# A change to a kernel

A Trainium2 kernel in raw Bass. Each change is traced through the code before it is run; then its result is given, and at the end why.

## The inputs

From the reference program:

~~~python
D_MODEL = 1024
BATCH = 1
SEQ = 2048
DEPTH = 1
MIX_WIDTH = D_MODEL
RET_WIDTH = MIX_WIDTH // 2
CONV_WIDTH = MIX_WIDTH - RET_WIDTH
RET_HEADS = 4
RET_HEAD_DIM = RET_WIDTH // RET_HEADS
CHUNK = 128
CONV_KERNEL = 31
MEM_LEN = 256
XATTN_HEADS = 4
XATTN_HEAD_DIM = D_MODEL // XATTN_HEADS
D_FF = 4 * D_MODEL
ROPE_THETA = 10000.0
EPS = 1e-6
IN_COLS = 4 * RET_WIDTH + 2 * CONV_WIDTH
kernel_name = "hybrid_retention_conformer_xattn_block"
_drawn_inputs = setup_inputs
def setup_inputs(seed: int = 0) -> dict:
    key = jax.random.key(seed)
    ks = jax.random.split(key, 24)
    f32 = jnp.float32
    def nrm(k, shape, scale):
        return jax.random.normal(k, shape, f32) * scale
    def gain(k, shape):
        return 1.0 + 0.05 * jax.random.normal(k, shape, f32)
    g0 = 1.0 - 2.0 ** (-5.0 - np.arange(RET_HEADS, dtype=np.float32))
    base_logit = jnp.asarray(np.log(g0) - np.log1p(-g0), f32)
    return {
        "x": jax.random.normal(ks[0], (BATCH, SEQ, D_MODEL), f32),
        "mem": jax.random.normal(ks[1], (BATCH, MEM_LEN, D_MODEL), f32),
        "positions": jnp.broadcast_to(jnp.arange(SEQ, dtype=jnp.int32), (BATCH, SEQ)),
        "mix_norm_w": gain(ks[2], (DEPTH, D_MODEL)),
        "w_in": nrm(ks[3], (DEPTH, D_MODEL, IN_COLS), D_MODEL ** -0.5),
        "ret_decay_f": base_logit[None] + 0.1 * jax.random.normal(ks[4], (DEPTH, RET_HEADS), f32),
        "ret_decay_b": base_logit[None] + 0.1 * jax.random.normal(ks[5], (DEPTH, RET_HEADS), f32),
        "ret_gn_w": gain(ks[6], (DEPTH, RET_WIDTH)),
        "ret_gn_b": nrm(ks[7], (DEPTH, RET_WIDTH), 0.02),
        "conv_w": nrm(ks[8], (DEPTH, CONV_KERNEL, 1, CONV_WIDTH), CONV_KERNEL ** -0.5),
        "conv_b": nrm(ks[9], (DEPTH, CONV_WIDTH), 0.02),
        "conv_ln_w": gain(ks[10], (DEPTH, CONV_WIDTH)),
        "conv_ln_b": nrm(ks[11], (DEPTH, CONV_WIDTH), 0.02),
        "w_out": nrm(ks[12], (DEPTH, MIX_WIDTH, D_MODEL), MIX_WIDTH ** -0.5),
        "xattn_norm_w": gain(ks[13], (DEPTH, D_MODEL)),
        "mem_norm_w": gain(ks[14], (DEPTH, D_MODEL)),
        "w_xq": nrm(ks[15], (DEPTH, D_MODEL, D_MODEL), D_MODEL ** -0.5),
        "w_xkv": nrm(ks[16], (DEPTH, D_MODEL, 2 * D_MODEL), D_MODEL ** -0.5),
        "w_xo": nrm(ks[17], (DEPTH, D_MODEL, D_MODEL), D_MODEL ** -0.5),
        "mlp_norm_w": gain(ks[18], (DEPTH, D_MODEL)),
        "w_ff1": nrm(ks[19], (DEPTH, D_MODEL, D_FF), D_MODEL ** -0.5),
        "w_ff2": nrm(ks[20], (DEPTH, D_FF, D_MODEL), D_FF ** -0.5),
        "final_norm_w": gain(ks[21], (D_MODEL,)),
    }
def setup_inputs(seed=0):
    import zlib
    import numpy as np
    out = dict(_drawn_inputs(seed))
    spreads = {}
    factors = {'ret_gn_w': 2.829,
     'ret_gn_b': 7.245,
     'conv_b': 3.812,
     'conv_ln_b': 6.903,
     'xattn_norm_w': 8.0,
     'mem_norm_w': 8.0,
     'mlp_norm_w': 6.601}
    for name, (base, spread) in spreads.items():
        noise = np.random.default_rng([zlib.crc32(name.encode()), seed]).standard_normal(out[name].shape)
        drawn = base * np.exp(spread * noise) if base else spread * noise
        out[name] = __import__('jax').numpy.asarray(drawn.astype(out[name].dtype))
    for name, factor in factors.items():
        out[name] = (out[name] * factor).astype(out[name].dtype)
    return out
~~~

## The kernel

This version passes the check below. Parts that the changes do not touch are left out, as marked.

~~~python
from contextlib import ExitStack
import numpy as np
import concourse.bass as bass
from concourse import mybir
F32 = mybir.dt.float32
F32R = mybir.dt.float32r
I32 = mybir.dt.int32
ALU = mybir.AluOpType
ACT = mybir.ActivationFunctionType
AX = mybir.AxisListType
P = 128
ROPE_THETA = 10000.0
# ... lines 13 to 15 left out
def build(nc, x, mem, positions, mix_norm_w, w_in, ret_decay_f, ret_decay_b, ret_gn_w, ret_gn_b,
          conv_w, conv_b, conv_ln_w, conv_ln_b, w_out, xattn_norm_w, mem_norm_w,
          w_xq, w_xkv, w_xo, mlp_norm_w, w_ff1, w_ff2, final_norm_w, rope_freq, out):
    S, D = x.shape[1], x.shape[2]
    M = mem.shape[1]
    KT = D // P
    NC = 512
    NS = S // NC
    HALF = S // 2
    NH = HALF // NC
    R = ret_gn_w.shape[1]
    CW = conv_b.shape[1]
    CT = CW // P
    TAPS = conv_w.shape[1]
    PAD = TAPS // 2
    HEADS = ret_decay_f.shape[1]
    HD = R // HEADS
    CH = S // P
# ... lines 34 to 44 left out
    GI, GP = {}, 0
# ... lines 46 to 66 left out
    G_HALF0 = HEADS * GP
# ... lines 68 to 81 left out
    wqk_d = nc.dram_tensor("wqk_d", [XH, 2, P, KT, M], F32).ap()
    vwo_d = nc.dram_tensor("vwo_d", [2, KT, P, D], F32).ap()
    tab_d = nc.dram_tensor("tab_d", [2, P, S], F32).ap()
    es = ExitStack()
    with es:
        def sem(name):
            return es.enter_context(nc.semaphore(name))
# ... lines 89 to 113 left out
        ps = es.enter_context(nc.psum_tensor("ps", [P, 8, NC], F32))
# ... lines 115 to 143 left out
        with ExitStack() as s2:
            def b2(name, shape=(P, S), dt=F32):
                return alloc(s2, name, list(shape), dt)
            qb_, qsb = b2("q_in"), b2("q_sw")
            st_b = b2("st_b", (P, CH, P))
            k_rot_b = b2("k_rot")
            q_rot_b = b2("q_rot")
            k_tok = b2("k_tok", (P, CH, P))
            q_f, q_b = b2("q_f"), b2("q_b")
            v_f, v_b = b2("v_f", (P, CH, P)), b2("v_b", (P, CH, P))
            st_f = b2("st_f", (P, CH, P))
            v_tok = b2("v_tok", (P, CH, P))
            sT = b2("sT", (P, CH, P))
# ... lines 157 to 160 left out
            xi_f, xi_b = b2("xi_f", (P, HEADS, P)), b2("xi_b", (P, HEADS, P))
            io_s = b2("io_s", (P, 2, P))
            b2("room", (P, 2, P))
            cos_t, sin_t = b2("cos_t"), b2("sin_t")
            vb = b2("v_in")
            kb_ = b2("k_in")
            b2("pad_room", (P, 2 * PAD + 2))
            cv_even, ksb = b2("cv_even", (P, CT, NC)), b2("k_sw")
# ... lines 169 to 173 left out
            yv, yr = b2("yv", (P, CH)), b2("yr", (P, CH))
        with ExitStack() as s3:
# ... lines 176 to 194 left out
            Y_AT = [0, 1, 2, 4, 3, 7, 6, 5]
            DOWN = (3, 2, 1, 0)
# ... lines 197 to 205 left out
        mm_done = sem("mm_done")
# ... lines 207 to 212 left out
        xt_mm, hi0, xt_free = sem("xt_mm"), sem("hi0"), sem("xt_free")
        pad_ok = sem("pad_ok")
        conv_step, acc_st = sem("conv_step"), sem("acc_st")
        st_st = [sem(f"st_st{n}") for n in range(NS)]
        kv_hi = sem("kv_hi")
        wt_hi, o_mm, m_mm = sem("wt_hi"), sem("o_mm"), sem("m_mm")
# ... lines 219 to 224 stand in the diff
            eng.wait_ge(bank_free, g + 1 + G0)
        def bank_left(eng, c, item, extra=0):
            g = place(c, item) + extra
            eng.wait_ge(proj_free[g % 4], PB * c + g // 4 + 1)
        def wait_alone(eng, which, value):
            eng.wait_ge(which, value)
            eng.sem_inc(passed, 1)
# ... lines 232 to 236 left out
        def start_at_one(eng, *semaphores):
            for which in semaphores:
                eng.sem_inc(which, 1)
        block = es.enter_context(nc.Block())
        l_q, l_qs, l_k, l_ks, l_v, l_g = (sem(n) for n in ("l_q", "l_qs", "l_k", "l_ks", "l_v", "l_g"))
        tab_in, tab, tab_sin, tab_st = (sem(n) for n in ("tab_in", "tab", "tab_sin", "tab_st"))
# ... lines 243 to 249 stand in the diff
        s_mm, s_ev, y_mm, y_sq = sem("s_mm"), sem("s_ev"), sem("y_mm"), sem("y_sq")
        y_red, y_std, y_rc, y_nrm, yt_mm = sem("y_red"), sem("y_std"), sem("y_rc"), sem("y_nrm"), sem("yt_mm")
        y_aff, y_out, y_st = sem("y_aff"), sem("y_out"), sem("y_st")
        c_in = [sem("c_in0"), sem("c_in1")]
        c_me, c_cen, c_sq, c_va, c_std, c_rc, c_mul, c_out, c_st = (
            sem(n) for n in ("c_me", "c_cen", "c_sq", "c_va", "c_std", "c_rc", "c_mul", "c_out", "c_st"))
# ... lines 256 to 270 left out
        def _(sp):
# ... lines 272 to 274 left out
            def load_x(n):
                for t in range(4):
                    at = n * NC + t * P
                    sp.dma_start(xt[n % 2][t][:, :], x[0, at:at + P, :]).then_inc(x_in[n % 2][t], 16)
# ... lines 279 to 285 left out
            def in_cols(c, name):
                return w_in[0, :, bass.ds((c + COL[name]) * P, P)]
            def first_values(c):
                columns(1, w_xkv[0, :, bass.ds((KT + 2 * c) * P, P)])
# ... lines 290 to 292 left out
            def proj_loads(c):
                if is_first(c):
                    split_of(c, "b")
                    columns(0, w_xkv[0, :, bass.ds((KT + 2 * c + 1) * P, P)])
# ... lines 297 to 304 left out
                    rows_of(1, w_xo[0, bass.ds(2 * c * P, P), :])
                else:
# ... lines 307 to 309 left out
                    columns(0, w_xkv[0, :, bass.ds((KT + 2 * c + 1) * P, P)])
# ... lines 311 to 313 left out
                    rows_of(1, w_xo[0, bass.ds(2 * c * P, P), :])
# ... lines 315 to 317 left out
                rows_of(0, w_xo[0, bass.ds((2 * c + 1) * P, P), :])
# ... lines 319 to 326 left out
                sp.wait_ge(mm_done, GP * c + GI["T0"] + 2)
# ... lines 328 to 334 left out
            sp.dma_start(dec[:, 0, :], ret_decay_f[0:1, :].to_broadcast([P, HEADS])).then_inc(dec_in, 16)
            sp.dma_start(dec[:, 1, :], ret_decay_b[0:1, :].to_broadcast([P, HEADS])).then_inc(dec_in, 16)
# ... lines 337 to 341 left out
            with sp.Fori(1, HEADS) as c:
                sp.wait_ge(mm_done, GP * (c - 1) + GI["T1"] + 2)
# ... lines 344 to 349 left out
            def load_k(h):
                sp.dma_start(kb_[:, :], proj_d[4 + h]).then_inc(l_k, 16)
            def load_ks(h):
                sp.dma_start(ksb[0:H2, :], proj_d[4 + h, H2:P]).then_inc(l_ks, 16)
                sp.dma_start(ksb[H2:P, :], proj_d[4 + h, 0:H2]).then_inc(l_ks, 16)
            def load_v(h):
                sp.dma_start(vb[:, :], proj_d[8 + h]).then_inc(l_v, 16)
            def load_q(h):
                sp.dma_start(qb_[:, :], proj_d[h]).then_inc(l_q, 16)
                sp.dma_start(qsb[0:H2, :], proj_d[h, H2:P]).then_inc(l_qs, 16)
                sp.dma_start(qsb[H2:P, :], proj_d[h, 0:H2]).then_inc(l_qs, 16)
# ... lines 361 to 371 left out
            sp.wait_ge(mm_done, GP * (HEADS - 1) + GI["K1"] + 1)
            sp.dma_start(sin_t[:, :], tab_d[0]).then_inc(l_sin, 16)
            sp.dma_start(cos_t[:, :], tab_d[1]).then_inc(l_cos, 16)
# ... lines 375 to 380 left out
            sp.wait_ge(mm_done, G_HALF0)
# ... lines 382 to 391 left out
            sp.wait_ge(k_rot, 1)
# ... lines 393 to 396 left out
            sp.wait_ge(q_rot, 1)
# ... lines 398 to 402 left out
            for h in range(HEADS):
                if h + 2 < HEADS:
                    sp.wait_ge(k_rot, h + 2)
                    load_k(h + 2)
                    load_ks(h + 2)
                    sp.wait_ge(q_rot, h + 2)
# ... lines 409 to 411 left out
                if h + 1 == HEADS:
                    sp.wait_ge(q_rot, HEADS)
                    sp.wait_ge(y_st, 16 * (HEADS - 1))
                    for k in Y_ORDER[:KT - 1]:
                        if k == 4:
                            sp.wait_ge(c_st, 16 * 2)
                        if k == 5:
                            sp.wait_ge(s_mm, 4 * HEADS)
                        if k == 7:
                            sp.wait_ge(y_mm, 4 * HEADS)
                        sp.dma_start(y_stage[:, Y_AT[k], :, :].rearrange("p a b -> p (a b)"), y_d[k, :, 0:HALF]).then_inc(y_in[k], 16)
                sp.wait_ge(y_out, 4 * (h + 1))
                n = NH if h + 1 == HEADS else 0
                sp.dma_start(y_d[h, :, n * NC:S], y_b[:, n:NS, :].rearrange("p a b -> p (a b)")).then_inc(y_st, 16)
# ... lines 426 to 435 left out
            for h in range(2):
# ... lines 437 to 450 left out
                def load_keys(hh):
                    for part in range(2):
                        sp.dma_start(REGION[hh % 2][part][:, :, :, :].rearrange("p s k m -> p (s k m)").bitcast(F32),
                                     wqk_d[hh, part].rearrange("p k m -> p (k m)")).then_inc(qk_in[hh % 2], 16)
# ... lines 455 to 462 left out
                sp.wait_ge(mm_done, G + G_XO)
# ... lines 464 to 471 left out
                for i in range(2, KT // 2):
                    for s in range(2):
                        sp.wait_ge(mm_done, G + G_XO + 4 * (i - 2) + (4 if i == 2 else 2 * s + 2))
                        load_values(i, s)
                sp.wait_ge(mm_done, G + G_XO + 12)
                with sp.Fori(0, FG) as g:
# ... lines 478 to 481 left out
                    with sp.Fori(0, KT // 2) as i:
                        for s in range(2):
                            load_weights(J + J_FF + 16 * g + KT + 2 * i + s, s,
                                         w_ff2[0, bass.ds(g * D, D), bass.ds((2 * i + s) * P, P)])
        @block.gpsimd
        def _(pool):
# ... lines 488 to 496 left out
            def split_weights(j, full, slot, used, which=mm_done):
                pool.wait_ge(w_full[slot], full)
                if used is not None:
                    wait_alone(pool, which, used)
                pool.tensor_scalar(whi[:, slot, :, :], wraw[:, slot, :, :], 1.0, 0.0, ALU.mult, ALU.add).then_inc(w_hi, 1)
# ... lines 502 to 504 left out
            def proj_split(c, name, used, which=mm_done):
# ... lines 506 to 535 left out
            with pool.Fori(1, HEADS) as c:
# ... lines 537 to 540 left out
            def swapped_k(h):
                pool.wait_ge(l_ks, 32 * h + 32)
                pool.tensor_tensor(ksb[:, :], ksb[:, :], sin_t[:, :], ALU.mult).then_inc(p_ks, 1)
            def swapped_q(h):
                pool.wait_ge(l_qs, 32 * h + 32)
                pool.tensor_tensor(qsb[:, :], qsb[:, :], sin_t[:, :], ALU.mult).then_inc(p_qs, 1)
            def straight_k(h):
                pool.wait_ge(l_k, 16 * h + 16)
                pool.tensor_tensor(kb_[:, :], kb_[:, :], cos_t[:, :], ALU.mult).then_inc(p_kc, 1)
            def straight_q(h):
# ... lines 551 to 564 stand in the diff
                        pool.wait_ge(l_g, 16 * h + 16)
                    pool.wait_ge(y_aff, 4 * h + j + 1)
                    dst = y_stage[:, Y_AT[HEADS - 1], i, :] if h == HEADS - 1 and i < NH else y_b[:, i, :]
# ... lines 568 to 584 stand in the diff
                    gated(h - 1)
                if h + 1 < HEADS:
                    straight_q(h + 1)
                    swapped_q(h + 1)
                    decayed_q(h + 1)
                if h + 2 < HEADS:
                    straight_k(h + 2)
                    swapped_k(h + 2)
                elif h + 2 == HEADS:
                    for s in range(2):
                        split_weights(J_HALF0 + s, 16 * FILLS * HEADS + 16, s, G_HALF0)
            gated(HEADS - 1)
            leave_phase(pool)
            for h in range(2):
                J = J_HALF0 + J_PER_HALF * h
                G = G_HALF0 + G_PER_HALF * h
# ... lines 601 to 604 left out
                with pool.Fori(1, KT // 2) as i:
                    for s in range(2):
                        split_weights(J + 2 * i + s, L + 16 * i, s, G + 4 * i + 2 * s - 2)
                with pool.Fori(0, FG) as g:
                    with pool.Fori(0, KT // 2) as i:
# ... lines 610 to 612 left out
                    with pool.Fori(0, KT // 2) as i:
# ... lines 614 to 617 left out
        def _(pe):
            def gemm(bank, slot, hi, lo, n, before=None, order=range(KT), block=None, whi=whi, wlo=wlo, behind=None):
                o = ps[:, bank, 0:n]
                if block is not None:
                    pe.wait_ge(w_hi, block + 1)
                for k in order:
                    if before is not None:
# ... lines 625 to 627 left out
                if block is not None:
                    pe.wait_ge(w_ready, block + 3)
                for k in order:
                    last = nc.tensor.matmul(o, wlo[:, slot, k, :], hi(k), start=False, stop=(k == order[-1]))
                    if behind is not None:
                        behind(k)
                last.then_inc(mm_done, 1)
# ... lines 635 to 657 left out
            def projections(c):
# ... lines 659 to 670 left out
                def values_out(r):
# ... lines 672 to 674 left out
                    if r == 0:
                        pe.wait_ge(pre_lo, 1 + 8 * c)
# ... lines 677 to 688 left out
                def query_rows(r):
                    slot, g = SLOT[f"Q{r}"], GI[f"T{r}"]
                    pe.wait_ge(w_full[slot], 16 * FILLS * c + 16 * NTH[f"Q{r}"] + 16)
                    for half in range(2):
# ... lines 693 to 695 left out
                        tr.then_inc(mm_done, 1)
                def keys_in(r):
# ... lines 698 to 701 left out
                    for k in range(KT):
                        if r == 0 and k % 2 == 0:
                            pe.wait_ge(pre_lo, 1 + 8 * c + k // 2 + 1)
# ... lines 705 to 742 left out
                for item in ORDER_0[2 * NS:] if is_first(c) else ORDER:
# ... lines 744 to 746 left out
                    elif kind == "O":
                        values_out(n)
                    elif kind == "T":
                        query_rows(n)
                    elif kind == "M":
# ... lines 752 to 755 left out
            with pe.Fori(1, HEADS) as c:
# ... lines 757 to 760 left out
            def value_tokens(h):
                pe.wait_ge(l_v, 16 * h + 16)
                for j in range(4):
                    if h == 0:
                        pe.wait_ge(proj_free[j], PB * HEADS)
                    else:
                        pe.wait_ge(kt_ev, 4 * h + min(j + 3, 4))
                        if j >= 2:
                            pe.wait_ge(vt_ev, 4 * h + j - 1)
                    for c in range(4):
                        cc = 4 * j + c
                        last = pe.transpose(ps[:, token_bank(h, j, 0), c * P:(c + 1) * P], vb[:, cc * P:(cc + 1) * P], ident[:, :])
                    last.then_inc(vt_mm, 1)
            def key_tokens(h):
                pe.wait_ge(k_rot, h + 1)
                for j in range(4):
                    if h and j >= 2:
                        pe.wait_ge(kt_ev, 4 * h + j - 1)
                    for c in range(4):
                        cc = 4 * j + c
                        last = pe.transpose(ps[:, token_bank(h, j, 4), c * P:(c + 1) * P], k_rot_b[:, cc * P:(cc + 1) * P], ident[:, :])
                    last.then_inc(kt_mm, 1)
            def chunk_states(h):
                pe.wait_ge(v2, 2 * h + 1)
                pe.wait_ge(kt_ev, 4 * h + 4)
                for i in range(4):
                    if h and i == 3:
                        pe.wait_ge(c_mul, CT * h)
                    for c in range(4):
                        cc = 4 * i + c
                        last = pe.matmul(ps[:, i, c * P:(c + 1) * P], k_tok[:, cc, :], v_f[:, cc, :], start=True, stop=True)
                    last.then_inc(kvf_mm, 1)
                pe.wait_ge(v2, 2 * h + 2)
                for j, i in enumerate(DOWN):
                    if h:
                        pe.wait_ge(y_aff, 4 * (h - 1) + j + 1)
                    for c in range(4):
                        cc = 4 * i + c
# ... lines 799 to 807 stand in the diff
                                         q_rot_b[:, cc * P:(cc + 1) * P], start=True, stop=True)
# ... lines 809 to 815 stand in the diff
                    cc = 4 * i + c
                    o = ps[:, 4 + i, c * P:(c + 1) * P]
                    pe.matmul(o, sT[:, cc, :], v_tok[:, cc, :], start=True, stop=False)
                    pe.matmul(o, q_f[:, cc * P:(cc + 1) * P], st_f[:, cc, :], start=False, stop=False)
                    last = pe.matmul(o, q_b[:, cc * P:(cc + 1) * P], st_b[:, cc, :], start=False, stop=True)
                last.then_inc(y_mm, 1)
# ... lines 822 to 853 left out
            def first_mix():
                first, late = Y_ORDER[:KT - 1], Y_ORDER[KT - 1]
                hi, lo = (lambda k, n: ahi[:, k, n, :]), (lambda k, n: alo[:, k, n, :])
                for s, n in S_FIRST:
                    bank_ready(G_HALF0 + 2 * s + n)
# ... lines 859 to 874 left out
                for s, n in S_FIRST:
# ... lines 876 to 879 left out
                    nc.tensor.matmul(o, wlo[:, s, late, :], hi(late, n), start=False, stop=True).then_inc(mm_done, 1)
            def stats(h, count, first):
                pe.wait_ge(ss_done, 2 + count)
                if first is not None:
# ... lines 884 to 1049 left out
        def _(act):
            start_at_one(act, tab_st, acc_st, o_mm, m_mm, *pre_st, *st_st)
            at = 0
            for v in (mix_norm_w, mem_norm_w, xattn_norm_w, mlp_norm_w, final_norm_w.rearrange("(a n) -> a n", a=1),
                      conv_b, conv_ln_w, conv_ln_b, ret_gn_w, ret_gn_b):
                n = v.shape[1] // P
                act.dma_start(vrow[at:at + n, :], v.rearrange("a (k p) -> (a k) p", p=P)).then_inc(vec_in, 16)
# ... lines 1057 to 1082 left out
            def evacuated(c, name, n):
                g = place(c, f"{name}{n}")
                act.wait_ge(mm_done, GP * c + g + 1)
# ... lines 1086 to 1116 left out
            def projected(c):
# ... lines 1118 to 1127 left out
                def decays():
                    for d in range(2):
                        act.activation(zeta[:, d, bass.ds(c, 1)], io_c[:, d:d + 1], ACT.Exp, bias=log_k,
                                       scale=lg[:, 5, d, bass.ds(c, 1)]).then_inc(dec_act, 1)
                    act.activation(gch[:, :, bass.ds(c, 1)], lg[:, 5, :, bass.ds(c, 1)], ACT.Exp, scale=float(P)).then_inc(dec_act, 1)
                    act.activation(dmask[:, bass.ds(c, 1), :], dmask[:, bass.ds(c, 1), :], ACT.Exp, bias=log_k).then_inc(dec_act, 1)
# ... lines 1134 to 1142 left out
                def high(name, dst):
                    g = place(c, name)
                    act.wait_ge(mm_done, GP * c + g + 1)
                    act.activation(dst, ps[:, g % 4, 0:M], ACT.Copy).then_inc(kv_hi, 1)
                def query_high(r):
                    slot, g = SLOT[f"Q{r}"], GI[f"T{r}"]
                    for half in range(2):
                        act.wait_ge(mm_done, GP * c + g + half + 1)
                        act.activation(whi[:, slot, 4 * half:4 * half + 4, :].rearrange("p k m -> p (k m)"),
                                       ps[:, (g + half) % 4, :], ACT.Copy).then_inc(wt_hi, 1)
# ... lines 1153 to 1155 left out
                def made_store(m):
                    act.wait_ge(pre_lo, 1 + 8 * c + m + 1)
                    if m < 4:
                        dst = vwo_d[:, 2 * c + m // 2, :, (m % 2) * NC:(m % 2 + 1) * NC].rearrange("a p n -> p a n")
                    else:
                        dst = wqk_d[c, :, :, 2 * (m - 4):2 * (m - 4) + 2, :].rearrange("a p k m -> p a (k m)")
                    act.dma_start(dst, pst[:, m % 2, :, :].bitcast(F32)).then_inc(pre_st[m % 2], 16)
# ... lines 1163 to 1169 left out
                act.dma_start(pos_i[:, :], positions[0:1, bass.ds(c * NC, NC)].to_broadcast([P, NC])).then_inc(tab_in, 16)
# ... lines 1171 to 1185 left out
                act.dma_start(tab_d[0, :, bass.ds(c * NC, NC)], ang[:, :]).then_inc(tab_st, 16)
                act.dma_start(tab_d[1, :, bass.ds(c * NC, NC)], turns[:, :]).then_inc(tab_st, 16)
# ... lines 1188 to 1214 left out
            projected(0)
            with act.Fori(1, HEADS) as c:
                projected(c)
            leave_phase(act)
            def query_decays(*heads):
                for h in heads:
                    for d, xi in ((0, xi_f), (1, xi_b)):
                        act.activation(xi[:, h, :], io_s[:, d, :], ACT.Exp, scale=lg[:, 5, d, h:h + 1]).then_inc(dec_act, 1)
            def key_evac(h):
                if h:
                    act.wait_ge(kvb_mm, 4 * h)
                for j in range(4):
                    act.wait_ge(kt_mm, 4 * h + j + 1)
                    act.activation(k_tok[:, 4 * j:4 * j + 4, :].rearrange("p c d -> p (c d)"), ps[:, 4 + j if h == 0 else j % 2, :],
                                   ACT.Copy).then_inc(kt_ev, 1)
# ... lines 1230 to 1236 left out
            def weighted_values(h, d):
                act.wait_ge(vt_ev, 4 * h + 4)
                if h:
                    act.wait_ge(kvb_mm, 4 * h)
                act.activation((v_f, v_b)[d][:, :, :], v_tok[:, :, :], ACT.Copy, scale=zeta[:, d, h:h + 1]).then_inc(v2, 1)
            def y_squares(h, j):
# ... lines 1243 to 1245 left out
                act.activation(w1[:, j % 2, :], ps[:, 4 + DOWN[j], :], ACT.Square).then_inc(y_sq, 1)
# ... lines 1247 to 1269 left out
            def split_high(h, tiles):
                for k in tiles:
                    if h == 0 and k == HEADS - 1:
                        act.wait_ge(y_out, 4 * (HEADS - 1) + NH)
                    elif k == HEADS - 1:
                        act.wait_ge(y_in[k], 16)
                    else:
                        act.wait_ge(y_in[k], 16 * h + 16)
                    if h == 0:
                        act.wait_ge(s_mm, 4 * HEADS)
                        if k >= HEADS:
                            act.wait_ge(y_mm, 4 * HEADS)
                    act.activation(ahi[:, k, :, :], y_stage[:, Y_AT[k], :, :], ACT.Copy).then_inc(ysp_hi, 1)
# ... lines 1283 to 1293 stand in the diff
                y_squares(h, 1)
                y_squares(h, 2)
                conv_squares(h, 0)
                conv_squares(h, 1)
                y_squares(h, 3)
                key_evac(h + 1)
# ... lines 1300 to 1304 left out
                weighted_values(h + 1, 0)
                affine(h, 0)
                affine(h, 1)
                weighted_values(h + 1, 1)
# ... lines 1309 to 1331 left out
            for h in range(2):
                G = G_HALF0 + G_PER_HALF * h
                H = H_PER_HALF * h
                Q = Q_PER_HALF * h
                def residual(i, u, hb, qb, norm, order=S_FIRST, half=None):
                    for idx, (s, n) in enumerate(order):
                        e = 4 * i + idx
                        if half is not None:
                            wait_alone(act, xr_mm, 16 * half + e + 1)
                            act.activation(res[:, 2 * i + s, n, :], ps[:, 4 + idx, :], ACT.Copy).then_inc(xr_cp, 1)
                        released(act, u + e)
                        act.activation(bhi[:, 2 * i + s, n, :], res[:, 2 * i + s, n, :], ACT.Copy,
                                       scale=vec[:, bass.ds(norm + 2 * i + s, 1)]).then_inc(hi_done, 1)
# ... lines 1345 to 1350 left out
                with act.Fori(h, KT // 2) as i:
                    residual(i, G, H, Q, V_XN, half=h)
# ... lines 1353 to 1384 left out
                if h == 0:
                    act.wait_ge(mm_done, G + G_FF + 32 * (FG - 1) + 16)
                    for k in Y_ORDER:
                        act.dma_start(y_stage[:, Y_AT[k], :, :].rearrange("p a b -> p (a b)"), y_d[k, :, HALF:S]).then_inc(y_in[k], 16)
                else:
                    act.wait_ge(mm_done, G + G_FF + 32 * (FG - 1) + 16)
                def finished(e, m, n):
# ... lines 1392 to 1394 left out
                    act.activation(zfin[:, m, n, :], res[:, m, n, :], ACT.Copy, scale=vec[:, bass.ds(V_FIN + m, 1)]).then_inc(zf, 1)
# ... lines 1396 to 1398 left out
                def final_rows(n, *tiles):
                    act.wait_ge(n_rc, 6 * h + 4 + n + 1)
                    for t in tiles:
# ... lines 1402 to 1409 left out
                        at = h * HALF + n * NC + t * P
                        act.dma_start(out[0, at:at + P, :], rows[:, t % 2, :]).then_inc(f_st[t % 2], 16)
# ... lines 1412 to 1420 left out
                if h == 0:
                    act.wait_ge(mm_done, G + G_PER_HALF)
# ... lines 1423 to 1435 left out
        def _(dve):
            start_at_one(dve, conv_step, pre_lo)
# ... lines 1438 to 1440 left out
            def scaled(first, tiles, which):
# ... lines 1442 to 1444 left out
                for t, tile in enumerate(tiles):
                    dve.tensor_scalar(tile[:, :], tile[:, :], rx[:, first + t:first + t + 1], None, ALU.mult).then_inc(x_sc, 1)
            def scale_x(n):
                scaled(4 * n, xt[n % 2], n + 1)
            def low_x(n):
                for k in range(KT):
                    dve.wait_ge(hi0, KT * n + k + 1)
                    dve.scalar_tensor_tensor(out=xlo[:, k, n, :], in0=ps[:, 4 + k % 4, :], scalar=vec[:, V_MIX + k:V_MIX + k + 1],
                                             in1=xhi[:, k, n, :], op0=ALU.mult, op1=ALU.subtract).then_inc(xt_free, 1)
            def gated(c, n):
                g = place(c, f"a{n}")
                bank_left(dve, c, f"b{n}")
                dve.wait_ge(mm_done, GP * c + g + 1)
                dve.tensor_tensor(upad[:, PAD + n * NC:PAD + (n + 1) * NC], ps[:, g % 4, :], st[:, n, :],
                                  ALU.mult).then_inc(proj_free[g % 4], 1)
# ... lines 1460 to 1475 left out
            for k in range(KT):
                dve.wait_ge(hi0, NS * KT + k + 1)
                dve.scalar_tensor_tensor(out=mlo[:, k, :], in0=ps[:, 4 + k % 4, 0:M], scalar=vec[:, V_MEM + k:V_MEM + k + 1],
                                         in1=mhi[:, k, :], op0=ALU.mult, op1=ALU.subtract).then_inc(xt_free, 1)
            dve.memset(upad[:, 0:PAD], 0.0).then_inc(pad_ok, 1)
            dve.memset(upad[:, PAD + S:], 0.0).then_inc(pad_ok, 1)
            dve.wait_ge(dec_in, 32)
            step(dve.scalar_tensor_tensor(out=lg[:, 0], in0=dec[:, :, :], scalar=-1.0, in1=dec[:, :, :],
                                          op0=ALU.mult, op1=ALU.max), 1)
            dve.wait_ge(dec_act, 1)
            step(dve.tensor_scalar(lg[:, 2], lg[:, 1], 1.0, None, ALU.add), 2)
            step(dve.tensor_scalar(lg[:, 4], lg[:, 2], -1.0, None, ALU.add), 3)
            step(dve.tensor_tensor(lg[:, 4], lg[:, 1], lg[:, 4], ALU.subtract), 4)
            step(dve.reciprocal(lg[:, 5], lg[:, 2]), 5)
            step(dve.tensor_tensor(lg[:, 4], lg[:, 4], lg[:, 5], ALU.mult), 6)
            dve.wait_ge(dec_act, 2)
            step(dve.tensor_tensor(lg[:, 4], lg[:, 4], lg[:, 3], ALU.add), 7)
# ... lines 1493 to 1496 left out
            dve.wait_ge(dpos, 1)
            step(dve.tensor_scalar(io_t[:, 1, :], io_0[:, :], 0.0, -1.0, ALU.min, ALU.mult), 10)
            for h in range(HEADS):
                dve.tensor_scalar(dmask[:, h, :], io_t[:, 0, :], lg[:, 5, 0, h:h + 1], None, ALU.mult).then_inc(dlin, 1)
                dve.wait_ge(dlin, h + 1)
# ... lines 1502 to 1508 stand in the diff
                    dve.tensor_tensor(hl[:, 1, :], ps[:, g % 4, 0:M], hl[:, 0, :], ALU.subtract).then_inc(proj_free[g % 4], 1)
                def query_low(r):
                    slot, g = SLOT[f"Q{r}"], GI[f"T{r}"]
                    for half in range(2):
                        cut = slice(4 * half, 4 * half + 4)
                        dve.wait_ge(wt_hi, 4 * c + 2 * r + half + 1)
                        dve.tensor_tensor(wlo[:, slot, cut, :].rearrange("p k m -> p (k m)"), ps[:, (g + half) % 4, :],
                                          whi[:, slot, cut, :].rearrange("p k m -> p (k m)"), ALU.subtract).then_inc(proj_free[(g + half) % 4], 1)
                def made_low(m):
                    dve.wait_ge(pre_hi, 8 * c + m + 1)
                    dve.tensor_tensor(pst[:, m % 2, 1, :], ps[:, 4 + m % 4, :], pst[:, m % 2, 0, :], ALU.subtract).then_inc(pre_lo, 1)
                def tap(t):
                    src = upad[:, t:t + S]
                    dve.wait_ge(conv_step, 1 + TAPS * c + t)
                    if t == 0:
                        dve.wait_ge(acc_st, 1 + 16 * c)
                        ins = dve.tensor_scalar(acc[:, :], src, taps[:, bass.ds(c, 1)], vec[:, bass.ds(V_CB + c, 1)],
                                                ALU.mult, ALU.add)
                    else:
                        ins = dve.scalar_tensor_tensor(out=acc[:, :], in0=src, scalar=taps[:, bass.ds(CT * t + c, 1)],
                                                       in1=acc[:, :], op0=ALU.mult, op1=ALU.add)
# ... lines 1530 to 1542 left out
                turn(1, dve.tensor_scalar(ang[:, :], ang[:, :], freq[:, 0:1], None, ALU.mult))
                turn(2, dve.tensor_scalar(turns[:, :], ang[:, :], float(1 / (2 * np.pi)), MAGIC, ALU.mult, ALU.add))
                turn(3, dve.tensor_scalar(turns[:, :], turns[:, :], -MAGIC, None, ALU.add))
                for m, part in enumerate(TWO_PI_PARTS):
                    turn(4 + m, dve.scalar_tensor_tensor(out=ang[:, :], in0=turns[:, :], scalar=-part, in1=ang[:, :],
                                                         op0=ALU.mult, op1=ALU.add))
                turn(7, dve.tensor_scalar(ang[:, :], ang[:, :], 3.1415925, -3.1415925, ALU.min, ALU.max))
                turn(8, dve.scalar_tensor_tensor(out=turns[:, :], in0=ang[:, :], scalar=-1.0, in1=ang[:, :],
                                                 op0=ALU.mult, op1=ALU.max))
# ... lines 1552 to 1562 left out
                made_low(0)
                made_low(1)
                taps_of(16, 18)
                made_low(2)
                made_low(3)
                taps_of(18, 21)
                low("K0", 2, khl[:, 0])
                query_low(0)
# ... lines 1571 to 1602 stand in the diff
                for c in range(CH - 1):
                    if c % 4 == 0:
                        dve.wait_ge(kvf_mm, 4 * h + c // 4 + 1)
                    dve.wait_ge(f_scan, 15 * h + c)
                    dve.scalar_tensor_tensor(out=st_f[:, c + 1, :], in0=st_f[:, c, :], scalar=gch[:, 0, h:h + 1],
                                             in1=ps[:, c // 4, (c % 4) * P:(c % 4 + 1) * P],
                                             op0=ALU.mult, op1=ALU.add).then_inc(f_scan, 1)
            def backward_scan(h, j):
                dve.wait_ge(kvb_mm, 4 * h + j + 1)
                for m in range(4 * j, min(4 * j + 4, CH - 1)):
                    c = CH - 1 - m
                    dve.wait_ge(b_scan, 15 * h + m)
                    dve.scalar_tensor_tensor(out=st_b[:, c - 1, :], in0=st_b[:, c, :], scalar=gch[:, 1, h:h + 1],
                                             in1=ps[:, 4 + c // 4, (c % 4) * P:(c % 4 + 1) * P],
                                             op0=ALU.mult, op1=ALU.add).then_inc(b_scan, 1)
            def masked_scores(h, j):
                i = DOWN[j]
                dve.wait_ge(s_mm, 4 * h + j + 1)
                dve.tensor_tensor(sT[:, 4 * i:4 * i + 4, :], ps[:, i, :].rearrange("p (c q) -> p c q", c=4),
                                  dmask[:, h, :].unsqueeze(1).to_broadcast([P, 4, P]), ALU.mult).then_inc(s_ev, 1)
            def square_sums(h, j):
                i = DOWN[j]
                dve.wait_ge(y_sq, 4 * h + j + 1)
                dve.tensor_reduce(yv[:, 4 * i:4 * i + 4], w1[:, j % 2, :].rearrange("p (c e) -> p c e", c=4), AX.X, ALU.add).then_inc(y_red, 1)
            def normalised(h):
# ... lines 1628 to 1630 left out
                for i in TURNS[h]:
                    dve.tensor_tensor(yn[:, 4 * i:4 * i + 4, :], ps[:, 4 + i, :].rearrange("p (c e) -> p c e", c=4),
                                      yr[:, 4 * i:4 * i + 4].unsqueeze(2).to_broadcast([P, 4, P]), ALU.mult).then_inc(y_nrm, 1)
            def conv_centre(h):
                dve.wait_ge(c_me, h + 1)
                for c in range(CT):
                    dve.scalar_tensor_tensor(out=cvs[h % 2][:, c, :], in0=ps[:, 3, :], scalar=-float(P) / CW, in1=cvs[h % 2][:, c, :],
                                             op0=ALU.mult, op1=ALU.add).then_inc(c_cen, 1)
            def conv_recip(h):
                dve.wait_ge(c_std, h + 1)
                dve.reciprocal(ps[:, 3, :], cr[:, :]).then_inc(c_rc, 1)
            def conv_norm(h):
                dve.wait_ge(c_rc, h + 1)
                for c in range(CT):
                    dve.tensor_tensor(cvs[h % 2][:, c, :], cvs[h % 2][:, c, :], ps[:, 3, :], ALU.mult).then_inc(c_mul, 1)
            def split_low(h, tiles):
# ... lines 1647 to 1664 stand in the diff
                else:
                    rotate_k(h + 1)
                square_sums(h, 1)
                conv_centre(h)
                square_sums(h, 2)
                square_sums(h, 3)
                if not last:
                    rotate_q(h + 1)
# ... lines 1673 to 1684 left out
            for h in range(2):
                G = G_HALF0 + G_PER_HALF * h
                H = H_PER_HALF * h
                Q = Q_PER_HALF * h
                def residual(i, g, hb, qb, norm, order=S_FIRST, half=None):
                    for idx, (s, n) in enumerate(order):
                        e = 4 * i + idx
                        m = 2 * i + s
                        dve.wait_ge(mm_done, g + e + 1)
                        if half is not None:
                            wait_alone(dve, xr_cp, 16 * half + e + 1)
                        dve.tensor_tensor(res[:, m, n, :], ps[:, idx, :], res[:, m, n, :], ALU.add).then_inc(bank_free, 1)
                        dve.wait_ge(hi_done, hb + e + 1)
                        dve.scalar_tensor_tensor(out=blo[:, m, n, :], in0=res[:, m, n, :], scalar=vec[:, bass.ds(norm + m, 1)],
                                                 in1=bhi[:, m, n, :], op0=ALU.mult, op1=ALU.subtract).then_inc(lo_done, 1)
                        dve.wait_ge(sq_done, qb + e + 1)
                        dve.wait_ge(ss_done, qb + e + 1 + (order is N_FIRST and idx % 2))
                        dve.tensor_tensor(ssq[:, n, :], ssq[:, n, :], sq[:, idx % 2, :], ALU.add).then_inc(ss_done, 1)
# ... lines 1703 to 1714 left out
                with dve.Fori(h, KT // 2) as i:
                    residual(i, G, H, Q, V_XN, half=h)
# ... lines 1717 to 1719 left out
                dve.tensor_scalar(rtx[:, :], rt[:, :], XSCALE, None, ALU.mult).then_inc(tok_rc, 1)
                dve.tensor_scalar(nrt[:, :], rt[:, :], -XSCALE, None, ALU.mult).then_inc(tok_rc, 1)
                zero_sums(1)
                dve.wait_ge(tok_rc, 2 * h + 2)
                def row_max(U):
                    c = slice(2 * (U % 4), 2 * (U % 4) + 2)
# ... lines 1726 to 1728 left out
                    dve.tensor_tensor(nb[:, c], mx[:, c], nrt[:, c], ALU.mult).then_inc(nb_done, 1)
                def normalise(U):
# ... lines 1731 to 1734 left out
                    for t in range(2):
                        dve.tensor_scalar(pr[:, U % 2, t, :], pr[:, U % 2, t, :], ri[:, 2 * u + t:2 * u + t + 1], None,
                                          ALU.mult).then_inc(p_nrm, 1)
# ... lines 1738 to 1755 left out
                def hidden(g):
                    with dve.Fori(0, KT // 2) as i:
                        for s in range(2):
                            for n in range(NH):
                                e = 4 * i + 2 * s + n
                                gg = G + G_FF + 32 * g + e
                                dve.wait_ge(mm_done, gg + 1)
                                dve.tensor_tensor(z[:, n, :], ps[:, 2 * s + n, :], rstd[:, n, :], ALU.mult).then_inc(bank_free, 1)
                                released(dve, gg)
                                dve.scalar_tensor_tensor(out=z[:, n, :], in0=z[:, n, :], scalar=0.0, in1=z[:, n, :],
                                                         op0=ALU.max, op1=ALU.mult).then_inc(z_up, 1)
# ... lines 1767 to 1769 left out
                def add_hidden(g):
                    with dve.Fori(0, KT // 2) as i:
                        for s in range(2):
                            for n in range(NH):
# ... lines 1774 to 1776 left out
                                dve.wait_ge(mm_done, gg + 1)
                                dve.tensor_tensor(res[:, m, n, :], ps[:, 2 * s + n, :], res[:, m, n, :], ALU.add).then_inc(bank_free, 1)
                def last_hidden(e, m, n, bank, again):
                    gg = G + G_FF + 32 * (FG - 1) + 16 + e
                    dve.wait_ge(mm_done, gg + 1)
                    dve.tensor_tensor(res[:, m, n, :], ps[:, bank, :], res[:, m, n, :], ALU.add).then_inc(bank_free, 1)
                    dve.wait_ge(sq_done, Q + 32 + e + 1)
                    dve.wait_ge(ss_done, Q + 32 + e + 1 + again)
                    dve.tensor_tensor(ssq[:, n, :], ssq[:, n, :], sq[:, e % 2 if isinstance(e, int) else n, :], ALU.add).then_inc(ss_done, 1)
# ... lines 1786 to 1789 left out
                def final_rows(n, *tiles):
                    for t in tiles:
# ... lines 1792 to 1795 left out
                        dve.tensor_scalar(rows[:, t % 2, NC:D], ps[:, 4 + 2 * (t % 2) + 1, :], rt[:, 4 * n + t:4 * n + t + 1], None,
                                          ALU.mult).then_inc(f_cd, 1)
# ... lines 1798 to 1826 left out
def kernel(**inputs):
# ... lines 1828 to 1835 left out
    half = 64
# ... lines 1837 to 1843 left out
~~~

## The check

Each version is built for the chip and then run in the instruction-level simulator with its race detector on. The run must end, and the outputs must be finite and agree with the reference within bounds. A version can fail by a data race, a semaphore race, a deadlock, NaN or inf, wrong values, a read of memory that it has not written, or a refusal by the build. The simulator fills memory that was never written with NaN and refuses most reads of bytes that still belong to an earlier tile. The race detector takes semaphore waits and drains, with what follows from them, as order. Queue order serves between TensorE's matmuls and transposes, except in the row-tile case below; on another engine it does not order a compute instruction's write after an earlier compute instruction's read, whatever the distance. It also counts as data races, when nothing orders them, two engines on one PSUM bank and 32-partition quadrant, reads included; two matmuls from different row tiles of one tiling mode into one bank and quadrant; and two Pool instructions in which different Q7 cores both read or both write the same 16 partitions, the cores being counted from each operand's start partition. A wait on an engine's compute instruction covers its earlier compute instructions. Most reads of SBUF or PSUM bytes last written under another tensor's name are refused, padding included.

## Change 1, to the kernel above

~~~diff
--- before.py
+++ after.py
@@ -219,6 +219,8 @@
         pre_hi, pre_lo = sem("pre_hi"), sem("pre_lo")
         pre_st = [sem("pre_st0"), sem("pre_st1")]
         G0 = 4
+        def decays_done(h, j=3):
+            return 2 * j + 2 if h == 0 else 8 + 2 * h
         DEC_LIN = 10 + HEADS
         DEC_EXP = 2 + 4 * HEADS
         def released(eng, g):
@@ -243,7 +245,7 @@
         dec_in, iot, dec_dve, dec_act = (sem(n) for n in ("dec_in", "iot", "dec_dve", "dec_act"))
         l_sin, l_cos, dpos, dlin, zero_st = sem("l_sin"), sem("l_cos"), sem("dpos"), sem("dlin"), sem("zero_st")
         p_qs, p_ks, p_qc, p_kc, p_qf = sem("p_qs"), sem("p_ks"), sem("p_qc"), sem("p_kc"), sem("p_qf")
-        r_q, r_k, q_rot, k_rot = sem("r_q"), sem("r_k"), sem("q_rotd"), sem("k_rotd")
+        r_q, r_k, q_rot, k_rot, q_half = sem("r_q"), sem("r_k"), sem("q_rotd"), sem("k_rotd"), sem("q_half")
         kt_mm, vt_mm, kt_ev, vt_ev = sem("kt_mm"), sem("vt_mm"), sem("kt_ev"), sem("vt_ev")
         v2, v_sum, v_cen = sem("v2"), sem("v_sum"), sem("v_cen")
         kvf_mm, kvb_mm, f_scan, b_scan = sem("kvf_mm"), sem("kvb_mm"), sem("f_scan"), sem("b_scan")
@@ -551,14 +553,20 @@
                 pool.wait_ge(l_q, 16 * h + 16)
                 pool.tensor_tensor(qb_[:, :], qb_[:, :], cos_t[:, :], ALU.mult).then_inc(p_qc, 1)
             def decayed_q(h):
-                pool.wait_ge(q_rot, h + 1)
+                if h:
+                    pool.wait_ge(q_rot, h + 1)
                 pool.wait_ge(dec_act, DEC_EXP + 2 * h + 2)
                 if h:
                     pool.wait_ge(y_mm, 4 * h)
-                for dst, xi in ((q_f, xi_f), (q_b, xi_b)):
-                    pool.tensor_tensor(dst[:, :].rearrange("p (c q) -> p c q", q=P),
-                                       q_rot_b[:, :].rearrange("p (c q) -> p c q", q=P),
-                                       xi[:, bass.ds(h, 1), :].to_broadcast([P, CH, P]), ALU.mult).then_inc(p_qf, 1)
+                for part in DOWN if h == 0 else (None,):
+                    at = slice(0, S) if part is None else slice(part * NC, (part + 1) * NC)
+                    chunks = (at.stop - at.start) // P
+                    for dst, xi in ((q_f, xi_f), (q_b, xi_b)):
+                        if part is not None:
+                            pool.wait_ge(q_half, 1 if part >= 2 else 2)
+                        pool.tensor_tensor(dst[:, at].rearrange("p (c q) -> p c q", q=P),
+                                           q_rot_b[:, at].rearrange("p (c q) -> p c q", q=P),
+                                           xi[:, bass.ds(h, 1), :].to_broadcast([P, chunks, P]), ALU.mult).then_inc(p_qf, 1)
             def gated(h):
                 for j, i in enumerate(TURNS[h]):
                     if j == 0:
@@ -568,17 +576,15 @@
                     pool.tensor_tensor(dst, y_b[:, i, :], gb[:, i * NC:(i + 1) * NC], ALU.mult).then_inc(y_out, 1)
             pool.wait_ge(l_sin, 16)
             swapped_k(0)
-            pool.wait_ge(l_cos, 16)
-            straight_k(0)
             pool.wait_ge(mm_done, G_HALF0)
             pool.wait_ge(bank_free, G_HALF0 + G0)
             pool.iota(io_s[:, 0, :], pattern=[[1, P]], base=1, channel_multiplier=0,
                       allow_small_or_imprecise_dtypes=True).then_inc(iot, 1)
             pool.iota(io_s[:, 1, :], pattern=[[-1, P]], base=P, channel_multiplier=0,
                       allow_small_or_imprecise_dtypes=True).then_inc(iot, 1)
-            swapped_q(0)
+            pool.wait_ge(l_cos, 16)
+            straight_q(0)
             decayed_q(0)
-            straight_k(1)
             swapped_k(1)
             for h in range(HEADS):
                 if h:
@@ -799,9 +805,12 @@
                         last = pe.matmul(ps[:, 4 + i, c * P:(c + 1) * P], k_tok[:, cc, :], v_b[:, cc, :], start=True, stop=True)
                     last.then_inc(kvb_mm, 1)
             def scores_in(h):
-                pe.wait_ge(q_rot, h + 1)
+                if h:
+                    pe.wait_ge(q_rot, h + 1)
                 pe.wait_ge(f_scan, 15 * h + 15)
                 for i in DOWN:
+                    if h == 0:
+                        pe.wait_ge(q_half, 1 if i >= 2 else 2)
                     for c in range(4):
                         cc = 4 * i + c
                         last = pe.matmul(ps[:, i, c * P:(c + 1) * P], k_rot_b[:, cc * P:(cc + 1) * P],
@@ -809,7 +818,7 @@
                     last.then_inc(s_mm, 1)
             def retained(h, j):
                 i = DOWN[j]
-                pe.wait_ge(p_qf, 2 * h + 2)
+                pe.wait_ge(p_qf, decays_done(h, j))
                 pe.wait_ge(s_ev, 4 * h + j + 1)
                 pe.wait_ge(b_scan, 15 * h + min(4 * j + 4, 15))
                 for c in range(4):
@@ -1283,11 +1292,9 @@
             value_evac(0)
             act.wait_ge(dec_act, DEC_EXP)
             weighted_values(0, 0)
-            key_evac(0)
+            weighted_values(0, 1)
             act.wait_ge(iot, 5)
-            query_decays(0)
-            weighted_values(0, 1)
-            query_decays(1, 2, 3)
+            query_decays(0, 1, 2, 3)
             act.wait_ge(phase, 5 * 1)
             for h in range(HEADS - 1):
                 y_squares(h, 0)
@@ -1502,7 +1509,21 @@
                 step(dve.scalar_tensor_tensor(out=dmask[:, h, :], in0=io_t[:, 1, :], scalar=lg[:, 5, 1, h:h + 1],
                                               in1=dmask[:, h, :], op0=ALU.mult, op1=ALU.add), 11 + h)
             dve.wait_ge(pad_ok, 2)
-            def projected(c):
+            def straight_k(h):
+                dve.wait_ge(l_k, 16 * h + 16)
+                dve.tensor_tensor(kb_[:, :], kb_[:, :], cos_t[:, :], ALU.mult).then_inc(r_k, 1)
+            def rotate_k(h):
+                if h < 2:
+                    dve.wait_ge(r_k, h + 1)
+                else:
+                    dve.wait_ge(p_kc, h - 1)
+                if h == 0:
+                    dve.wait_ge(mm_done, G_HALF0)
+                else:
+                    dve.wait_ge(s_mm, 4 * h)
+                dve.wait_ge(p_ks, h + 1)
+                dve.tensor_tensor(k_rot_b[:, :], kb_[:, :], ksb[:, :], ALU.add).then_inc(k_rot, 1)
+            def projected(c, between=None):
                 def low(name, order, hl):
                     g = place(c, name)
                     dve.wait_ge(kv_hi, 4 * c + order + 1)
@@ -1571,32 +1592,42 @@
                 taps_of(21, TAPS)
                 low("K1", 3, khl[:, 1])
                 query_low(1)
-                for m in range(4, 8):
-                    made_low(m)
+                made_low(4)
+                made_low(5)
+                if between is not None:
+                    between()
+                made_low(6)
+                made_low(7)
+            def first_keys():
+                dve.wait_ge(l_cos, 16)
+                straight_k(0)
+                rotate_k(0)
             projected(0)
-            with dve.Fori(1, HEADS) as c:
+            with dve.Fori(1, HEADS - 1) as c:
                 projected(c)
+            projected(HEADS - 1, first_keys)
             dve.sem_inc(bank_free, G_HALF0 + G0)
             leave_phase(dve)
-            def rotate_k(h):
-                dve.wait_ge(p_kc, h + 1)
-                if h == 0:
-                    dve.wait_ge(mm_done, G_HALF0)
-                else:
-                    dve.wait_ge(s_mm, 4 * h)
-                dve.wait_ge(p_ks, h + 1)
-                dve.tensor_tensor(k_rot_b[:, :], kb_[:, :], ksb[:, :], ALU.add).then_inc(k_rot, 1)
+            def first_queries():
+                dve.wait_ge(l_sin, 16)
+                dve.wait_ge(l_qs, 32)
+                dve.tensor_tensor(qsb[:, :], qsb[:, :], sin_t[:, :], ALU.mult).then_inc(r_q, 1)
+                dve.wait_ge(r_q, 1)
+                dve.wait_ge(p_qc, 1)
+                for half in range(2):
+                    at = slice((1 - half) * HALF, (2 - half) * HALF)
+                    dve.tensor_tensor(q_rot_b[:, at], qb_[:, at], qsb[:, at], ALU.add).then_inc(q_half, 1)
+                dve.wait_ge(q_half, 2)
+                dve.sem_inc(q_rot, 1)
             def rotate_q(h):
-                if h == 0:
-                    dve.wait_ge(l_q, 16)
-                    dve.wait_ge(l_cos, 16)
-                    dve.tensor_tensor(qb_[:, :], qb_[:, :], cos_t[:, :], ALU.mult).then_inc(r_q, 1)
-                    dve.wait_ge(r_q, 1)
-                else:
-                    dve.wait_ge(p_qc, h)
-                    dve.wait_ge(p_qf, 2 * h)
-                dve.wait_ge(p_qs, h + 1)
+                dve.wait_ge(p_qc, h + 1)
+                dve.wait_ge(p_qf, decays_done(h - 1))
+                dve.wait_ge(p_qs, h)
                 dve.tensor_tensor(q_rot_b[:, :], qb_[:, :], qsb[:, :], ALU.add).then_inc(q_rot, 1)
+            def first_key_evac():
+                for j in range(4):
+                    dve.wait_ge(kt_mm, j + 1)
+                    dve.tensor_copy(k_tok[:, 4 * j:4 * j + 4, :], ps[:, 4 + j, :].rearrange("p (c e) -> p c e", c=4)).then_inc(kt_ev, 1)
             def forward_scan(h):
                 if h:
                     dve.wait_ge(y_mm, 4 * h)
@@ -1647,18 +1678,21 @@
                 for k in tiles:
                     dve.wait_ge(ysp_hi, KT * h + Y_ORDER.index(k) + 1)
                     dve.tensor_tensor(alo[:, k, :, :], y_stage[:, Y_AT[k], :, :], ahi[:, k, :, :], ALU.subtract).then_inc(ysp_lo, 1)
-            rotate_k(0)
             dve.memset(st_f[:, 0, :], 0.0).then_inc(zero_st, 1)
             dve.memset(st_b[:, CH - 1, :], 0.0).then_inc(zero_st, 1)
-            rotate_q(0)
+            first_key_evac()
             dve.wait_ge(dec_act, DEC_EXP)
             dve.wait_ge(zero_st, 2)
             for h in range(HEADS):
                 last = h + 1 == HEADS
                 forward_scan(h)
+                if h == 0:
+                    first_queries()
                 for j in range(4):
                     backward_scan(h, j)
                     masked_scores(h, j)
+                if h == 0:
+                    straight_k(1)
                 square_sums(h, 0)
                 if last:
                     split_low(0, [0, 1, 2])
~~~

### Trace

1. The diff, hunk by hunk.
- `decays_done(h, j)` is added: 2j+2 for head 0, 8+2h otherwise.
- Semaphore `q_half` is added.
- Pool `decayed_q(0)` becomes four column parts in the order 3, 2, 1, 0, two instructions each, gated by `q_half`. It touches `q_f`, `q_b`, `q_rot_b` and `p_qf`.
- The Pool prologue loses `straight_k(0)`, `straight_k(1)` and `swapped_q(0)`, and gains `straight_q(0)`. It touches `kb_`, `qb_`, `qsb`, `p_kc`, `p_qc` and `p_qs`.
- PE `scores_in(0)` waits on `q_half`, and `retained` waits on `decays_done`.
- ACT loses `key_evac(0)` and does `weighted_values(0, 1)` earlier.
- DVE gets `straight_k`, a moved `rotate_k`, and `between` inside `projected`, placed after `made_low(5)` and before `made_low(6)`. Its loop ends at HEADS-1, and the last projection is traced with c=3.
- DVE gets `first_queries`, a changed `rotate_q`, and `first_key_evac` (PSUM banks 4 to 7, `k_tok`, `kt_ev`).
- The DVE prologue and head loop are reordered to call these.

2. Do the key counts still match? Pool now calls `straight_k(2)` and `straight_k(3)`, so `p_kc` reaches 1 and 2. `rotate_k(2)` waits for h-1 = 1 and `rotate_k(3)` waits for 2. For heads 0 and 1, DVE raises `r_k` to 1 and 2, and `rotate_k` waits for h+1. `p_ks` still counts all four heads from Pool. These values agree.

3. Query counts. `straight_q(0)` makes `p_qc` 1, which `first_queries` awaits. Head 1 makes it 2, and `rotate_q(1)` waits for 2. `swapped_q(1)` is now the first increment of `p_qs`, and `rotate_q(h)` waits for h, so heads 1, 2 and 3 wait for 1, 2 and 3. `p_qf` reaches 8 in head 0, then 10, 12 and 14. `rotate_q(1)` waits for 8 and `rotate_q(2)` for 10. `retained(0, 0)` waits for 2, which is part 3 in both `q_f` and `q_b`; `retained(0, 3)` waits for 8; `retained(3, j)` waits for 14. All agree.

4. Are the halves the right ones? `at = slice((1 - half) * HALF, (2 - half) * HALF)` gives columns 1024:2048 first and 0:1024 second. Parts 3 and 2 wait for `q_half` 1, parts 1 and 0 for 2. `scores_in(0)` uses the same rule. The sequencer increment `dve.sem_inc(q_rot, 1)` follows `dve.wait_ge(q_half, 2)`, so it does not run ahead of the adds. The reload of `qb_` and `qsb` after `q_rot` 1 is covered.

5. Could the new order deadlock? `rotate_k(0)` waits for `mm_done` G_HALF0 before `made_low(6)` and `made_low(7)` have run. The M groups use banks `4 + m % 4`, so groups 4 to 7 need only the results 0 to 3 evacuated. The printed `pre_lo` waits on PE ask for at most 1 + 8c + 4 within a projection. DVE has by then done `made_low(5)`, `low("K1")` and `query_low(1)`, so PE can finish on the printed lines.
In the second phase, `forward_scan(0)` needs `kt_ev` 4 through PE. `first_key_evac` stands before it and needs only `kt_mm`. Pool's `decayed_q(0)` then waits for `first_queries`, whose Pool input `p_qc` stands earlier in Pool's queue. ACT's `query_decays` needs value transposes and `iot`, both reachable. No cycle appears.
The position of `load_k(0)` on the sync queue is left out, but even behind `sp.wait_ge(mm_done, G_HALF0)` it would still be reached, unless an unseen wait intervenes.

6. What ordered the start of `key_tokens(0)`? It waits `pe.wait_ge(k_rot, h + 1)`. The guard `if h and j >= 2` is off for head 0. Its transposes go to `token_bank(0, j, 4)`. That helper is left out, but both the removed `key_evac(0)` and the new `first_key_evac` read `ps[:, 4 + j, :]`, so the targets are banks 4, 5, 6 and 7.
Before the change, `rotate_k(0)` followed all of `projected` on DVE. The wait on `k_rot` therefore covered `made_low(6)` and `made_low(7)`, which read `ps[:, 4 + m % 4, :]`, banks 6 and 7.

7. What orders it now? For c=3 DVE issues `made_low(4)` (bank 4), `made_low(5)` (bank 5), then `between()`, whose `rotate_k(0)` raises `k_rot` to 1, then `made_low(6)` (bank 6) and `made_low(7)` (bank 7). The wait on `k_rot` covers instructions before the increment, not the two after it. PE may then transpose into banks 6 and 7 while DVE still has to read them. ACT's high-part reads of the same banks lose their cover too, since it ran through the `pre_hi` waits of `made_low(6)` and `made_low(7)`.

8. Does another wait on PE close this? `value_tokens(0)` waits for `l_v` 16 and `proj_free[j]` at PB*HEADS. `made_low` increments `pre_lo`, not `proj_free`. The `bank_free` increment stands after the last projection, but the printed waiter there is Pool, not PE. Lines 757 to 760 and 822 to 853, where PE leaves the phase and calls the helpers, are left out, as is the place of `load_v(0)` among the sync waits. The explicit `proj_free` wait for head 0 would be redundant if PE already waited for DVE to end the phase. On the printed lines nothing orders the pair. PSUM has no arbitration: the Trainium skill's page "PSUM — Partial Sum Buffer" says that a TensorE write beside a reader on one bank and quadrant is a collision.

9. Remaining places. `first_key_evac` copies PSUM to SBUF in fp32 on DVE, which is legal, and `kt_mm` orders it. `chunk_states(0)` still waits for `kt_ev` 4. ACT's head-1 increments of `kt_ev` come after head-0 work that needed 4, so the counts do not mix. `v_b` written earlier is ordered behind `vt_ev` 4; what lay there in the first phase is not printed. `k_rot_b` is written after G_HALF0 groups are done, so PE's old reads are covered.
Tracing c=3 as a Python integer depends on `is_first`, whose definition is left out, so that remains a smaller risk.

10. Weighing: counts, halves and waits for liveness agree. The one open fault is that PE transposes of head 0's keys into banks 6 and 7 are released by a `k_rot` that now precedes the DVE reads of those banks. The forecast is a data race on PSUM, unless an unlisted PE wait covers the end of DVE's projection.

Verdict before the run: it fails with a data race (chance of passing: 30 in 100).

### Result

The version failed with a data race.

~~~text
PsumBankConflict: PSUM bank conflict (core 0): PE WRITE(ps) and the earlier Activation READ(ps) both use PSUM bank 6, partitions 0-31, and nothing orders them: the earlier instruction is Activation instruction #418 and engine PE is only synchronized with Activation instructions through #416.
Prior Instruction I-10569 : ACT Activation wait:S[pre_st0]>=R[Activation_tmp_10488] out=[dt.float32r@pst_set:[[2048, 128], [1, 512]]] in=[dt.float32@ps_set+3072:[[4096, 128], [1, 512]], 0, 1, 0] func=ActivationFunctionType.Copy  update:S[pre_hi]++1
Current Instruction I-3306 :  PE Matmult out=[dt.float32@ps_set+3072:[[4096, 128], [1, 128]]] in=[dt.float32@ident_set:[[128, 128], [1, 128]], dt.float32@k_rot_set+1024:[[2048, 128], [1, 128]]] start_tensor_calc=True stop_tensor_calc=True is_transpose=True tile_size=(128, 128) tile_position=(0, 0) 
~~~

## Trying a fix

Step 7 found this: ACT #418, which increments `pre_hi`, reads bank 6 for `made_low(6)`. PE instruction I-3306 transposes `k_rot` there, covered only through #416. Head 0's last two key groups need `pre_lo` 32 and 33; each covers the matching ACT and DVE reads.

~~~diff
--- before.py
+++ after.py
@@ -781,4 +781,6 @@
                 pe.wait_ge(k_rot, h + 1)
                 for j in range(4):
+                    if h == 0 and j >= 2:
+                        pe.wait_ge(pre_lo, 1 + 8 * (HEADS - 1) + 4 + j + 1)
                     if h and j >= 2:
                         pe.wait_ge(kt_ev, 4 * h + j - 1)
~~~

`pre_lo` starts at 1 and gains 8 per projection, so 32 and 33 mean that `made_low(6)` and `made_low(7)` are complete, and behind their `pre_hi` waits the ACT reads too. DVE issues both before `first_key_evac`, so no cycle arises. The remaining risk is a second race hidden so far: `v_b`, now written without the cover of `key_evac(0)`, may share bytes with first-phase buffers whose places are left out. Chance of passing: 77 in 100.

The patched version passed the check.

The run confirms that the two waits order the key transposes into banks 6 and 7; the patched version was not run on a chip. The patch cures the fault and gives up only the unsafe overlap on those banks. Tying the ACT read to `made_low(6)` infers from left-out ACT lines, though `pre_hi` and the bank fit. The feared race on `v_b` did not appear. No test took either wait alone.

## Why change 1 failed

The rule is in the check's text and in the Trainium skill's page "PSUM — Partial Sum Buffer": a TensorE write beside a ScalarE read on one bank and quadrant collides, with error 1004 and wrong reads. Before the change the place of `rotate_k(0)` after the whole last projection kept them apart. A chip could be harmed where the two overlap; not run.

The trace in hindsight. The forecast was right. Steps 6 and 7 decided it, and the reported pair is the one that step 7 names with "ACT's high-part reads of the same banks lose their cover too". Step 8 left open whether an unlisted PE wait closes the gap; the message settles that none orders the reported pair. Step 9's doubt about `is_first` with c = 3 is settled by the patched version, which passed the check with that call in it. Step 5's liveness argument, partly on unseen sync waits, is borne out by the patched version, which ran to its end.

To carry over. When a semaphore increment is moved ahead of other work on its engine, list every access that its waiters were ordered behind only through that position, including a third engine's reads, and check each PSUM bank for a wait that remains.
